# A change to a kernel

A Trainium2 kernel in Tile for eight cores. Each change is traced through the code before it is run; then its result is given, and at the end why.

## The inputs

From the reference program:

~~~python
D_MODEL = 1024
BATCH = 1
SEQ = 1024
DEPTH = 1
N_META = 16
BLOCK = 128
WINDOW = 128
N_PAD = BLOCK - N_META
ROPE_THETA = 10000.0
SWA_HEADS = 8
SWA_KV_HEADS = 2
SWA_HEAD_DIM = 64
MLA_HEADS = 4
MLA_Q_RANK = 256
MLA_KV_RANK = 256
MLA_NOPE_DIM = 128
MLA_ROPE_DIM = 64
MLA_V_DIM = 128
SWA_Q_COLS = SWA_HEADS * SWA_HEAD_DIM
SWA_KV_COLS = SWA_KV_HEADS * SWA_HEAD_DIM
MLA_OUT_COLS = MLA_HEADS * MLA_V_DIM
D_MIX = SWA_Q_COLS + MLA_OUT_COLS
IN_SPLITS = (SWA_Q_COLS, SWA_Q_COLS + SWA_KV_COLS, SWA_Q_COLS + 2 * SWA_KV_COLS,
             SWA_Q_COLS + 2 * SWA_KV_COLS + MLA_Q_RANK,
             SWA_Q_COLS + 2 * SWA_KV_COLS + MLA_Q_RANK + MLA_KV_RANK)
IN_COLS = SWA_Q_COLS + 2 * SWA_KV_COLS + MLA_Q_RANK + MLA_KV_RANK + MLA_ROPE_DIM
N_GROUPS = 4
EXPERTS_PER_GROUP = 8
N_EXPERTS = N_GROUPS * EXPERTS_PER_GROUP
TOP_K = 2
D_EXPERT = 256
LN_EPS = 1e-5
RMS_EPS = 1e-6
ALPHA = (2.0 * DEPTH) ** 0.25
BETA = (8.0 * DEPTH) ** -0.25
NEG = -1e30
~~~

The reference program's inputs, by name, type and shape, before any split over the cores:

~~~text
x: bfloat16 [1, 1024, 1024]
meta_tokens: bfloat16 [16, 1024]
ln_in_g: bfloat16 [1024]
ln_in_b: bfloat16 [1024]
w_in: bfloat16 [1, 1024, 1344]
swa_sinks: bfloat16 [1, 8]
mla_q_norm_g: bfloat16 [1, 256]
mla_w_uq: bfloat16 [1, 256, 768]
mla_kv_norm_g: bfloat16 [1, 256]
mla_w_ukv: bfloat16 [1, 256, 1024]
swa_out_norm_g: bfloat16 [1, 512]
mla_out_norm_g: bfloat16 [1, 512]
w_o: bfloat16 [1, 1024, 1024]
ln1_g: bfloat16 [1, 1024]
ln1_b: bfloat16 [1, 1024]
moe_w_group: bfloat16 [1, 1024, 4]
moe_b_group: bfloat16 [1, 4]
moe_w_router: bfloat16 [1, 1024, 32]
moe_b_router: bfloat16 [1, 32]
moe_w_gate: bfloat16 [1, 32, 1024, 256]
moe_w_up: bfloat16 [1, 32, 1024, 256]
moe_w_down: bfloat16 [1, 32, 256, 1024]
ln2_g: bfloat16 [1, 1024]
ln2_b: bfloat16 [1, 1024]
~~~

## The kernel

This version passes the check below. Parts that the changes do not touch are left out, as marked.

~~~python
import math
import numpy as np
import ml_dtypes
from contextlib import ExitStack
from concourse import mybir
import concourse.bass as bass
from concourse.libnrt import CoreAddress, get_dma_mask_from_physical
from concourse.replica_groups import logical_to_physical_core_id
BF = mybir.dt.bfloat16
F32 = mybir.dt.float32
U32 = mybir.dt.uint32
OP = mybir.AluOpType
AF = mybir.ActivationFunctionType
AX = mybir.AxisListType
G = [list(range(8))]
C8 = ("core_a", "core_b", "hbm")
ALPHA = 2.0 ** 0.25
AH = 1.1875
LN_EPS = 1e-5
RMS_EPS = 1e-6
NEG = -1e30
CAP = 128
NROW = 8 * CAP
NK = NROW // 128
NT = 5
ACT_ONEHOT = (3,)
def input_shard_spec():
    return {
        "x": (None, C8, None),
        "moe_w_gate": (None, C8, None, None),
        "moe_w_up": (None, C8, None, None),
        "moe_w_down": (None, C8, None, None),
    }
def _tables():
    inv = 10000.0 ** (-np.arange(0, 64, 2, dtype=np.float32) / 64)
    i = np.arange(128)
    sc = np.float32(192 ** -0.5)
    def cs(pos):
        a = pos.astype(np.float32)[:, None] * inv[None, :]
        return np.cos(a).astype(np.float32), np.sin(a).astype(np.float32)
    cm, sm = cs(np.arange(16))
# ... lines 42 to 45 left out
    for r in range(8):
# ... lines 47 to 61 left out
        if r == 0:
            j = np.arange(128)
            prev = (j[None, :] < 16) & (j[None, :] + 112 > i[:, None])
        else:
            prev = i[None, :] > i[:, None]
        own = i[None, :] <= i[:, None]
# ... lines 68 to 88 left out
def send_to(arm, home, src=None):
    node = arm.node_id_4 if arm is not None else 0
    to = logical_to_physical_core_id(home, node)
    me = int(arm) % 128 if arm is not None else logical_to_physical_core_id(src, node)
    return CoreAddress.from_physical(to), get_dma_mask_from_physical(me, to)
def kernel(tc, ins, outs):
    nc = tc.nc
    V, S, P, T, SY = nc.vector, nc.scalar, nc.gpsimd, nc.tensor, nc.sync
# ... lines 97 to 102 left out
    with es:
        p1 = es.enter_context(tc.tile_pool(name="p1", bufs=1))
        p3 = es.enter_context(tc.tile_pool(name="p3", bufs=2))
        p2 = es.enter_context(tc.tile_pool(name="p2", bufs=2))
        psb = es.enter_context(tc.tile_pool(name="psb", bufs=2, space=bass.MemoryType.PSUM))
        pss = es.enter_context(tc.tile_pool(name="pss", bufs=4, space=bass.MemoryType.PSUM))
        dp = es.enter_context(tc.tile_pool(name="dp", bufs=1, space=bass.MemoryType.DRAM))
# ... lines 110 to 113 left out
        def t(shape, dt, name):
            if name in shared:
                return p1.tile(shape, dt, name=name, tag=shared[name])
            if name in ("h1p", "t1", "h2p", "t2", "lnx_xh", "hres2", "xr"):
                return p3.tile(shape, dt, name=name, tag="w4")
            return p1.tile(shape, dt, name=name)
        def big():
            return psb.tile([128, 1024], F32, tag="big", name="big")
        def sm():
            return pss.tile([128, 512], F32, tag="sm", name="sm")
        def smb():
            return pss.tile([128, 1024], BF, tag="sm", name="smb")
        ET = mybir.EngineType
        with tc.manual_schedule(engines={ET.PE, ET.DVE, ET.Activation, ET.Pool, ET.SP}):
# ... lines 128 to 141 left out
            def row(n):
                return ins[n][:] if len(ins[n].shape) == 1 else ins[n][0]
            def vec_load(dst, rows, base, eng):
                o = 0
                for n, k in rows:
                    eng.dma_start(dst[o:o + k, :], row(n).rearrange("(k p) -> k p", p=128))
                    voff[n] = base + o
                    o += k
# ... lines 150 to 172 left out
            def rows_bc(dst, n):
                SY.dma_start(dst, row(n).unsqueeze(0).to_broadcast([128, dst.shape[1]]))
# ... lines 175 to 214 left out
            def vec_T(src, n, b):
                vps = smb()
                T.transpose(vps[:, 0:n], src[:], ident[0:n, 0:n])
                V.tensor_copy(vT[:, b:b + n], vps[:, 0:n])
            def vcol(n, k):
                return vT[:, voff[n] + k:voff[n] + k + 1]
            def rsqrt(out, in_ap, mul, eps, n):
                tmp = p2.tile([128, 1], F32, tag="rs_tmp", name="rs_tmp")
                k = 0 if eps == LN_EPS else 1
                S.activation(tmp[0:n], in_ap, AF.Sqrt, bias=epst[0:n, k:k + 1], scale=mul)
                V.reciprocal(out, tmp[0:n])
            def ln_stats(src, n, nm, st=None):
                if st is None:
                    st = t([128, 2, 6], F32, nm + "_st")
                    for k in range(2):
                        V.bn_stats(st[0:n, k], src[0:n, k * 512:(k + 1) * 512])
                mv = t([128, 2], F32, nm + "_mv")
                V.bn_aggr(mv[0:n], st[0:n])
                r = t([128, 1], F32, nm + "_r")
                rsqrt(r[0:n], mv[0:n, 1:2], 1.0, LN_EPS, n)
                return mv, r
            hT = t([128, 2, 8, 144], BF, "hT")
            XC, MC = slice(0, 128), slice(128, 144)
            def ln_scale(src, n, nm, mv, r):
                xh = t([n, 1024], F32, nm + "_xh")
                for i in range(2):
                    V.tensor_scalar(xh[:, i * 512:(i + 1) * 512], src[:, i * 512:(i + 1) * 512], mv[0:n, 0:1], r[0:n],
                                    OP.subtract, OP.mult)
                return xh
            def nat(ps, cols, n, lo, w, split=2, part=None, ks=(0, 8)):
                last = split * 8 - 1
                for i in range(split * 8):
                    if (part is None or i // 8 == part) and ks[0] <= i % 8 < ks[1]:
                        T.matmul(ps[0:n, 0:w], hT[:, i // 8, i % 8, cols], w_in[:, i % 8, lo:lo + w], start=(i == 0), stop=(i == last))
                return ps
            def rope_nat(src, n, H, c_, s_, tag):
                ta = p2.tile([128, H, 2, 32], F32, tag="wa", name=tag + "a")
                tb = p2.tile([128, H, 2, 32], F32, tag="wb", name=tag + "b")
                sv = src.rearrange("p (h t c) -> p h t c", t=2, c=32)
                cb_ = c_.unsqueeze(1).unsqueeze(1).to_broadcast([n, H, 2, 32])
                sb_ = s_.unsqueeze(1).to_broadcast([n, H, 32])
                V.tensor_tensor(ta[0:n], sv, cb_, OP.mult)
                V.scalar_tensor_tensor(tb[0:n, :, 0], sv[:, :, 1], -1.0, sb_, OP.mult, OP.mult)
                V.tensor_tensor(tb[0:n, :, 1], sv[:, :, 0], sb_, OP.mult)
                return ta, tb
            PP = t([128, 4 * 1152 + 4 * 9 * 128], BF, "PP")
# ... lines 261 to 264 left out
            def ssq_of(ps, n, w, tag):
                junk = p2.tile([128, 512], BF, tag="sg", name="junk")
                ssq = t([128, 1], F32, tag + "_ssq")
                S.activation(junk[0:n, 0:w], ps, AF.Square, accum_out=ssq[0:n])
                rr = t([128, 1], F32, tag + "_rr")
                rsqrt(rr[0:n], ssq[0:n], 1.0 / w, RMS_EPS, n)
                return rr
            def ssq_part(ps, w, tag):
                junk = p2.tile([128, 512], BF, tag="sg", name="junk")
                ssq = t([128, 2], F32, tag + "_ss2")
                S.activation(junk[:, 0:w], ps, AF.Square, accum_out=ssq[:, 0:1])
                S.activation(ssq[:, 1:2], ssq[:, 0:1], AF.Sqrt, bias=epst[:, 1:2], scale=1.0 / w)
                return ssq[:, 1:2]
# ... lines 278 to 285 left out
            def fill(n, w=512):
                for _ in range(n):
                    T.matmul(fd[:, 0:w], zt[:, 0:128], zt[:, 0:w], start=True, stop=True, skip_group_check=True)
# ... lines 289 to 310 left out
            GRP = [(V, 0, 4), (V, 4, 5), (S, 5, 8)]
            NV = 5
# ... lines 313 to 322 left out
            def h_part(dst):
                for (eng, a, b), ps in zip(GRP, lnT):
                    for k in range(a, b):
                        src = ps[:, (k - a) * 128:(k - a + 1) * 128]
                        if eng is V:
                            V.tensor_scalar(dst[:, k], src, vcol("ln_in_g", k), vcol("ln_in_b", k), OP.mult, OP.add)
                        else:
                            S.activation(dst[:, k], src, AF.Identity, bias=vcol("ln_in_b", k), scale=vcol("ln_in_g", k))
            h_part(hT[:, 0, :, XC])
# ... lines 332 to 367 left out
            def ka_rope(dst, c):
                V.tensor_tensor(ka1[:, c], kar[:, c], cosT[:, c], OP.mult)
                V.tensor_tensor(ka2[:, c], pr[:, c], sinT[:, c], OP.mult)
                V.tensor_tensor(dst, ka1[:, c], ka2[:, c], OP.add)
# ... lines 372 to 383 left out
            cqn = p2.tile([128, 256], F32, tag="sg", name="cqn")
# ... lines 385 to 408 left out
            SC = 192 ** -0.5
# ... lines 410 to 413 left out
            def q_nope(a):
                qn = sm()
                for h in range(2):
                    for i in range(4):
                        T.matmul(qn[:, h * 128:(h + 1) * 128], w_uq[:, i % 2, (2 * a + h) * 192:(2 * a + h) * 192 + 128], cqT[:, i // 2, i % 2],
                                 start=(i == 0), stop=(i == 3))
                qns.append(qn[:, 0:256].rearrange("p (h q) -> p h q", h=2))
                S.copy(qnT[:, 0, 2 * a:2 * a + 2], qns[a])
            def q_nope_lo(a):
                hh = slice(2 * a, 2 * a + 2)
                V.tensor_tensor(qnT[:, 1, hh], qns[a], qnT[:, 0, hh], OP.subtract)
# ... lines 425 to 448 left out
            def q_lat(k):
                for h in range(4):
                    for i in range(2):
                        T.matmul(qls[k][:, h * 128:(h + 1) * 128], wukT[:, h, k], qnT[:, i, h], start=(i == 0), stop=(i == 1))
# ... lines 453 to 462 left out
            def swa_q_mm(k0, k1):
                for k in range(k0, k1):
                    T.matmul(qps, hT[:, 0, k, XC], w_in[:, k, 0:512], start=(k == 0), stop=(k == 7))
# ... lines 466 to 470 left out
            def meta_rows():
                rmk_j = p2.tile([128, 512], BF, tag="sg", name="junk")
                S.activation(rmk_j[0:16, 0:256], mkv[0:16, 0:256], AF.Square, accum_out=rmk[0:16, 0:1])
                P.tensor_scalar(rmk[0:16, 1:2], rmk[0:16, 0:1], 1.0 / 256, RMS_EPS, OP.mult, OP.add)
                P.tensor_tensor(rmk[0:16, 0:1], rmk[0:16, 1:2], mhalf[0:16], OP.pow)
                ta, tb = rope_nat(mkv[0:16, 320:384], 16, 1, cosM, sinM, "kr")
                V.tensor_tensor(krm[0:16, 0:64], ta[0:16].rearrange("p h t c -> p h (t c)"), tb[0:16].rearrange("p h t c -> p h (t c)"), OP.add)
                S.activation(meta_kv[0:16], mkv[0:16, 0:256], AF.Copy, scale=rmk[0:16, 0:1])
                S.copy(every[0:16, 0, 768:896], mkv[0:16, 384:512])
                ka_rope(every[:, 0, 640:656], MC)
                S.activation(act0[:], epst[:, 0:1], AF.Exp)
# ... lines 482 to 488 left out
            def meta_T():
                tpm = smb()
                for c, src in enumerate((meta_kv[:, 0:128], meta_kv[:, 128:256], krm)):
                    T.transpose(tpm[:, c * 128:(c + 1) * 128], src, ident)
                V.tensor_copy(meta_kvT[:], tpm[:, 0:384].rearrange("p (c q) -> p c q", q=128)[:, :, 0:16])
            def meta_scores():
                mps = sm()
                mpss.append(mps)
                for h in range(4):
                    o_ = mps[:, h * 16:(h + 1) * 16]
                    T.matmul(o_, qlT[:, 0, h], meta_kvT[:, 0], start=True, stop=False)
                    T.matmul(o_, qlT[:, 1, h], meta_kvT[:, 1], start=False, stop=False)
                    T.matmul(o_, qrT[:, h], meta_kvT[:, 2], start=False, stop=True)
            def meta_max():
                mps = mpss[0]
                V.tensor_copy(msc[:].rearrange("p h k -> p (h k)"), mps[:, 0:64])
                V.tensor_reduce(mmax[:], msc[:], axis=AX.X, op=OP.max)
# ... lines 506 to 509 left out
            def swa_q_rope():
                ta, tb = rope_nat(qps, 128, 8, cosA, sinA, "qa")
                qab.append((ta, tb))
            def swa_qas():
                ta, tb = qab[0]
                V.tensor_tensor(qas[:].rearrange("p m a c -> p a m c"), ta[:].rearrange("p (a m) t c -> p a m (t c)", a=2),
                                tb[:].rearrange("p (a m) t c -> p a m (t c)", a=2), OP.add)
            def swa_prev():
                V.tensor_copy(pkv, every[:, bass.ds(vpid, 1), 640:896].rearrange("p o c -> p (o c)"))
            def swa_qT():
                tp = smb()
                for m in range(4):
                    T.transpose(tp[:, m * 128:(m + 1) * 128], qas[:, m].rearrange("p a c -> p (a c)"), ident)
                V.tensor_copy(qaz[0:64, 0].rearrange("p m q -> p (m q)"), tp[0:64, 0:512])
                S.copy(qaz[64:128, 1].rearrange("p m q -> p (m q)"), tp[64:128, 0:512])
# ... lines 525 to 529 left out
            HS = [slice(0, 4), slice(4, 8)]
            def swa_scores(gq):
                sps = big()
                sv = sps[:].rearrange("p (h k) -> p h k", k=256)
                for i in range(2):
                    T.matmul(sv[:, 2 * i:2 * i + 2], ident, smask[:, 0:256].unsqueeze(1).to_broadcast([128, 2, 256]), start=True, stop=False,
                             skip_group_check=True)
                for m in range(4):
                    T.matmul(sv[:, m].rearrange("p (b k) -> p b k", b=2), qaz[:, gq, m], own_prev, start=False, stop=True,
                             skip_group_check=True)
                return sv
            def swa_max(gq, sv):
                hs = HS[gq]
                V.tensor_reduce(smax[:, hs], sv, axis=AX.X, op=OP.max)
                V.tensor_tensor(smax[:, hs], smax[:, hs], sinkb[:, hs], OP.max)
                V.tensor_scalar(nsm[:, hs], smax[:, hs], -1.0, None, OP.mult)
            def swa_exp(gq, sv):
                for m in range(4):
                    h = 4 * gq + m
                    S.activation(Psw[:, h], sv[:, m], AF.Exp, bias=nsm[:, h:h + 1], accum_out=ssum[:, h:h + 1])
            def swa_pT(gq, copy=V.tensor_copy):
                tp = smb()
                for m in range(4):
                    h = 4 * gq + m
                    for b in range(2):
                        j = m * 2 + b
                        T.transpose(tp[:, j * 128:(j + 1) * 128], Psw[:, h, b * 128:(b + 1) * 128], ident)
                copy(PswT[:, HS[gq]].rearrange("p h b q -> p (h b q)"), tp[:])
            def swa_pv(gq):
                for m in range(4):
                    h = 4 * gq + m
                    T.matmul(oa[gq][:, m * 64:(m + 1) * 64], PswT[:, h, 0], va_own[:, 64 * gq:64 * gq + 64], start=True, stop=False)
                    T.matmul(oa[gq][:, m * 64:(m + 1) * 64], PswT[:, h, 1], pkv[:, 128 + 64 * gq:192 + 64 * gq], start=False, stop=True)
# ... lines 563 to 567 left out
            def m_scores(h, mid=None):
                sp = big()
                for w, c in ((qlT[:, 0, h], 256), (qrT[:, h], 512), (qlT[:, 1, h], 384)):
                    for n in range(2):
                        T.matmul(sp[:, n * 512:(n + 1) * 512], w, ev[:, 4 * n:4 * n + 4, c:c + 128], start=(c == 256), stop=False,
                                 skip_group_check=True)
                if mid:
                    mid()
                T.matmul(sp[:, bass.ds(ppid * 128, 128)], ident, smask[:, 0:128], start=False, stop=True, skip_group_check=True)
                return sp
            def m_reduce(h, sp):
                V.tensor_reduce(mx[:, h:h + 1], sp[:], axis=AX.X, op=OP.max)
            def m_max(h, sp):
                m_reduce(h, sp)
                m_exp(h, sp)
            def m_exp(h, sp):
                V.tensor_scalar(nmx[:, h:h + 1], mx[:, h:h + 1], mmax[:, h:h + 1], -1.0, OP.max, OP.mult)
                S.activation(Pm[:, h, 0:1024], sp[:], AF.Exp, bias=nmx[:, h:h + 1], accum_out=msum[:, h, 0:1])
                S.activation(Pm[:, h, 1024:1040], msc[:, h], AF.Exp, bias=nmx[:, h:h + 1], accum_out=msum[:, h, 1:2])
            def m_pT(h, copy=V.tensor_copy):
                tp = smb()
                for j in range(8):
                    T.transpose(tp[:, j * 128:(j + 1) * 128], Pm[:, h, j * 128:(j + 1) * 128], ident)
                tpm_ = smb()
                T.transpose(tpm_[:, 0:128], Pm[:, h, 1024:1152], ident)
                copy(PmT[:, h, 0:8].rearrange("p j q -> p (j q)"), tp[:])
                copy(PmT[:, h, 8], tpm_[:, 0:128])
            def m_pv(h):
                olp = sm()
                for c in range(2):
                    o_ = olp[:, c * 128:(c + 1) * 128]
                    for j in range(8):
                        T.matmul(o_, ev[:, j, c * 128:(c + 1) * 128], PmT[:, h, j], start=(j == 0), stop=False)
                    T.matmul(o_, meta_kv[:, c * 128:(c + 1) * 128], PmT[:, h, 8], start=False, stop=True)
                return olp
# ... lines 603 to 607 left out
            def ob_out(h, olp):
                V.tensor_copy(olT[:, h].rearrange("p c q -> p (c q)"), olp[:, 0:256])
                V.tensor_tensor(ms1[:, h:h + 1], msum[:, h, 0:1], msum[:, h, 1:2], OP.add)
                V.reciprocal(mrec[:, h:h + 1], ms1[:, h:h + 1])
            def ob_mm(h):
                obp = sm()
                for c in range(2):
                    T.matmul(obp[:, 0:128], olT[:, h, c], w_uv[:, c, h], start=(c == 0), stop=(c == 1))
                return obp
            def ob_norm(h, obp, eng=V):
                if eng is V:
                    V.tensor_scalar(obb[:, h], obp[:, 0:128], mrec[:, h:h + 1], None, OP.mult)
                else:
                    S.activation(obb[:, h], obp[:, 0:128], AF.Copy, scale=mrec[:, h:h + 1])
            def ob_sq(h):
                junk = p2.tile([128, 512], BF, tag="sg", name="junk")
                S.activation(junk[:, 0:128], obb[:, h], AF.Square, accum_out=ssb[:, h:h + 1])
            def ob_T(h, eng=V):
                tp = smb()
                T.transpose(tp[:, 0:128], obb[:, h], ident)
                if eng is V:
                    V.tensor_scalar(obT[:, h], tp[:, 0:128], vT[:, 24 + h:25 + h], None, OP.mult)
                else:
                    S.activation(obT[:, h], tp[:, 0:128], AF.Copy, scale=vT[:, 24 + h:25 + h])
            def o_mm(ps, oT, k, k0, start, stop):
                for n in range(2):
                    T.matmul(ps[n], oT[:, k], w_o[:, k0 + k, H2[n]], start=start, stop=stop)
# ... lines 635 to 643 left out
            hall = dp.tile([1024, 1024], BF, name="hall")
# ... lines 645 to 653 left out
            def w_load(e, parts=(0, 1, 2)):
                for i in parts:
                    d, n = ((wg, "gate"), (wu, "up"), (wd, "down"))[i]
                    SY.dma_start(d[:, e], ins["moe_w_" + n][0, e].rearrange("(k p) c -> p k c", p=128))
# ... lines 658 to 661 left out
            ypack = dp.tile([NROW, 1024], BF, name="ypack")
            ypack2 = dp.tile([NROW, 1024], BF, name="ypack2")
            ydr = dp.tile([NROW, 1024], BF, name="ydr")
            def clear(dst):
                SY.dma_start(dst[:].rearrange("(z p) f -> p z f", p=128), zt[:].unsqueeze(1).to_broadcast([128, NK, 1024]))
# ... lines 667 to 687 left out
            m_max(1, sp1)
            m_pT(0, S.copy)
            swa_q_rope()
            swa_qas()
            sp2 = m_scores(2)
            m_pT(1, S.copy)
            m_max(2, sp2)
            swa_prev()
            swa_qT()
            for c in range(2):
                V.tensor_scalar(w_uv[:, c], w_ukv[:, c].rearrange("p (h c) -> p h c", c=256)[:, :, 128:256],
                                vT[:, gkv + c:gkv + c + 1], None, OP.mult)
            olp = m_pv(0)
            ob_out(0, olp)
            sp3 = m_scores(3)
            m_pT(2, S.copy)
            m_max(3, sp3)
            olp = m_pv(1)
            ob_out(1, olp)
            sw0 = swa_scores(0)
            swa_max(0, sw0)
            m_pT(3, S.copy)
            swa_exp(0, sw0)
            sw1 = swa_scores(1)
            swa_max(1, sw1)
            sk = t([128, 8], F32, "sk")
            V.tensor_tensor(sk[:], sinkb, smax[:], OP.subtract)
            swa_exp(1, sw1)
            S.activation(sk[:], sk[:], AF.Exp)
            S.activation(act0[:], epst[:, 0:1], AF.Sqrt)
            obp0, obp1 = ob_mm(0), ob_mm(1)
            ob_norm(0, obp0)
            ob_norm(1, obp1)
            olp = m_pv(2)
            ob_out(2, olp)
            ob_T(0)
            ob_T(1)
            olp = m_pv(3)
            swa_pT(0)
            ob_out(3, olp)
            mpb_ = big()
            mpb = [mpb_[:, H2[n]] for n in range(2)]
            o_mm(mpb, obT, 0, 4, True, False)
            obp2 = ob_mm(2)
            ob_norm(2, obp2, S)
            swa_pT(1)
            ob_sq(0)
            ob_sq(1)
            ob_sq(2)
            oaT = t([128, 4, 128], BF, "oa_oT")
            oab = t([128, 8, 64], BF, "oab")
            oaf = oab[:].rearrange("p h c -> p (h c)")
            srec = t([128, 8], F32, "srec")
            oa = [sm()[:, 0:256], sm()[:, 0:256]]
            def oa_norm(gq):
                hs = HS[gq]
                V.tensor_tensor(oab[:, hs], oa[gq].rearrange("p (h c) -> p h c", c=64),
                                srec[:, hs].unsqueeze(2).to_broadcast([128, 4, 64]), OP.mult)
            def oa_T(gq):
                tp = smb()
                for k in range(2):
                    T.transpose(tp[:, k * 128:(k + 1) * 128], oaf[:, (2 * gq + k) * 128:(2 * gq + k + 1) * 128], ident)
                V.tensor_scalar(oaT[:, 2 * gq], tp[:, 0:128], vT[:, 20 + 2 * gq:21 + 2 * gq], None, OP.mult)
                S.activation(oaT[:, 2 * gq + 1], tp[:, 128:256], AF.Copy, scale=vT[:, 21 + 2 * gq:22 + 2 * gq])
            swa_pv(0)
            V.tensor_tensor(ssum[:], ssum[:], sk[:], OP.add)
            V.reciprocal(srec[:], ssum[:])
            oa_norm(0)
            o_mm(mpb, obT, 1, 4, False, False)
            obp3 = ob_mm(3)
            ob_norm(3, obp3, S)
            ob_T(2, S)
            ob_sq(3)
            swa_pv(1)
            oa_norm(1)
            o_mm(mpb, obT, 2, 4, False, False)
            ob_T(3)
            oa_T(0)
            rra = ssq_of(oaf, 128, 512, "oa")
            sb3 = t([128, 1], F32, "sb3")
            V.tensor_reduce(sb3[:], ssb[:], axis=AX.X, op=OP.add)
            rrb = t([128, 1], F32, "rrb")
            rsqrt(rrb[:], sb3[:], 1.0 / 512, RMS_EPS, 128)
            o_mm(mpb, obT, 3, 4, False, True)
            oa_T(1)
            mpa_ = big()
            mpa = [mpa_[:, H2[n]] for n in range(2)]
            o_mm(mpa, oaT, 0, 0, True, False)
            o_mm(mpa, oaT, 1, 0, False, False)
            hres2 = t([128, 1024], F32, "hres2")
            for n in range(2):
                V.scalar_tensor_tensor(hres2[:, H2[n]], mpb[n], rrb[:], hA[:, H2[n]], OP.mult, OP.add)
            for n in range(2):
                for k in (2, 3):
                    T.matmul(mpa[n], oaT[:, k], w_o[:, k, H2[n]], start=False, stop=(k == 3))
            t1 = t([128, 1024], F32, "t1")
            fd1 = big()
            for _ in range(4):
                T.matmul(fd1[:, 0:512], zt[:, 0:128], zt[:, 0:512], start=True, stop=True, skip_group_check=True)
            h1p = t([128, 1024], F32, "h1p")
            hs1 = t([128, 8], F32, "hs1")
            hq2 = p2.tile([128, 512], BF, tag="sg", name="hq2")
            for i in range(2):
                V.scalar_tensor_tensor(h1p[:, H2[i]], mpa[i], rra[:], hres2[:, H2[i]], OP.mult, OP.add, accum_out=hs1[:, i:i + 1])
                S.activation(hq2[:], h1p[:, H2[i]], AF.Square, accum_out=hs1[:, 2 + i:3 + i])
            m1 = hs1[:, 4:5]
            V.tensor_scalar(m1, hs1[:, 0:1], hs1[:, 1:2], 1.0 / 1024, OP.add, OP.mult)
            nm1 = hs1[:, 7:8]
            V.tensor_scalar(nm1, m1, -1.0, None, OP.mult)
            S.activation(t1[:, H2[1]], h1p[:, H2[1]], AF.Identity, bias=nm1)
            P.tensor_tensor(t1[:, H2[1]], t1[:, H2[1]], g1[:, H2[1]], OP.mult)
            V.tensor_tensor(hs1[:, 5:6], m1, nm1, OP.mult)
            V.scalar_tensor_tensor(t1[:, 0:256], h1p[:, 0:256], m1, g1[:, 0:256], OP.subtract, OP.mult)
            V.tensor_scalar(hs1[:, 6:7], hs1[:, 2:3], hs1[:, 3:4], 1.0 / 1024, OP.add, OP.mult)
            V.tensor_scalar(hs1[:, 6:7], hs1[:, 6:7], hs1[:, 5:6], 0.0, OP.add, OP.max)
            S.activation(hs1[:, 6:7], hs1[:, 6:7], AF.Sqrt, bias=epst[:, 0:1])
            V.scalar_tensor_tensor(t1[:, 256:512], h1p[:, 256:512], m1, g1[:, 256:512], OP.subtract, OP.mult)
            r1 = t([128, 1], F32, "ln1_r")
            V.reciprocal(r1[:], hs1[:, 6:7])
            for _ in range(5):
                T.matmul(fd1[:, 0:512], zt[:, 0:128], hq2[:], start=True, stop=True, skip_group_check=True)
            xn1 = t([128, 1024], BF, "xn1")
            for i in range(2):
                V.scalar_tensor_tensor(xn1[:, H2[i]], t1[:, H2[i]], r1[:], b1[:, H2[i]], OP.mult, OP.add)
            def transposed(dst, src, act_only=False):
                for i in range(2):
                    tp = smb()
                    for k in range(4):
                        kk = 4 * i + k
                        T.transpose(tp[:, k * 128:(k + 1) * 128], src[:, kk * 128:(kk + 1) * 128], ident)
                    d = dst[:, 4 * i:4 * i + 4].rearrange("p k q -> p (k q)")
                    if i and not act_only:
                        V.tensor_copy(d, tp[:, 0:512])
                    else:
                        S.copy(d, tp[:, 0:512])
            rt = t([128, 2], F32, "rt")
            cc.remote_dma_broadcast_einops(hall[0:512], xn1[0:64], remote_sem=cc.sems[0], repeat="R p f -> S (R p) f")
            h1T = t([128, 8, 128], BF, "h1T")
            transposed(h1T, xn1)
            lps = sm()
            T.matmul(lps[:, 0:40], ones[0:1], rb16[:], start=True, stop=False, skip_group_check=True)
            lg, le = lps[:, 0:8], lps[:, 8:40]
            for k in range(8):
                T.matmul(lps[:, 0:40], h1T[:, k], w_r[:, k], start=False, stop=(k == 7), skip_group_check=True)
            fd2 = big()
            def warm5(n):
                for _ in range(n):
                    T.matmul(fd2[:, 0:512], zt[:, 0:128], zt[:, 0:512], start=True, stop=True, skip_group_check=True)
            warm5(5)
            gm8 = t([128, 8], F32, "gm8")
            V.max(gm8[:], lg)
            gi8 = t([128, 8], U32, "gi8")
            V.max_index(gi8[:], gm8[:], lg)
            ing = t([128, 32], F32, "ing")
            pen = t([128, 4], F32, "pen")
            V.tensor_tensor(pen[:], iota128[:, 0:4], gi8[:, 0:1].to_broadcast([128, 4]), OP.not_equal)
            V.scalar_tensor_tensor(ing[:].rearrange("p (g e) -> p g e", e=8), pen[:].unsqueeze(2).to_broadcast([128, 4, 8]), -3e38,
                                   le.rearrange("p (g e) -> p g e", e=8), OP.mult, OP.add)
            em8 = t([128, 8], F32, "em8")
            V.max(em8[:], ing[:])
            ei8 = t([128, 8], U32, "ei8")
            V.max_index(ei8[:], em8[:], ing[:])
            cc.remote_dma_broadcast_einops(route[:], ei8[:, 0:2], remote_sem=cc.sems[1], repeat="R p f -> S p R f")
            cc.remote_dma_broadcast_einops(hall[512:1024], xn1[64:128], remote_sem=cc.sems[2], repeat="R p f -> S (R p) f")
            cc.wait_inc(cc.sems[1], 16, acquire=[route[:]])
            cc.wait_inc(cc.sems[0], 16, acquire=[hall[0:512]])
            cc.wait_inc(cc.sems[2], 16, acquire=[hall[512:1024]])
            ccx.__exit__(None, None, None)
            ngm = t([128, 1], F32, "ngm")
            V.tensor_scalar(ngm[:], gm8[:, 0:1], -1.0, None, OP.mult)
            gex = t([128, 4], F32, "gex")
            gsum = t([128, 1], F32, "gsum")
            S.activation(gex[:], lg[:, 0:4], AF.Exp, bias=ngm[:], accum_out=gsum[:])
            wk = t([128, 2], F32, "wk")
            d12 = t([128, 1], F32, "d12")
            V.tensor_tensor(d12[:], em8[:, 1:2], em8[:, 0:1], OP.subtract)
            S.activation(d12[:], d12[:], AF.Exp)
            den = t([128, 1], F32, "den")
            V.tensor_scalar(den[:], d12[:], 1.0, gsum[:], OP.add, OP.mult)
            V.reciprocal(wk[:, 0:1], den[:])
            V.tensor_tensor(wk[:, 1:2], wk[:, 0:1], d12[:], OP.mult)
            sd = t([128, 1], F32, "sd")
            S.activation(sd[:], den[:], AF.Silu)
            warm5(4)
            M = t([128, 8, 4], BF, "Mx")
            Mk = t([128, 2, 8, 4], F32, "Mk")
            V.tensor_tensor(Mk[:], route[:].rearrange("p r k -> p k r").unsqueeze(3).to_broadcast([128, 2, 8, 4]),
                            eloc.unsqueeze(1).unsqueeze(1).to_broadcast([128, 2, 8, 4]), OP.is_equal)
            V.tensor_tensor(M[:], Mk[:, 0], Mk[:, 1], OP.add)
            pps = sm()
            pv = pps[:, 0:32].rearrange("p (r e) -> p r e", e=4)
            T.matmul(pv, upper, M[:], start=True, stop=False, skip_group_check=True)
            for s in range(1, 8):
                T.matmul(pv[:, s:8], ones, M[:, 0:8 - s], start=False, stop=(s == 7), skip_group_check=True)
            qps_ = sm()
            qv = qps_[:, 0:32].rearrange("p (r e) -> p r e", e=4)
            T.matmul(qv, upper, M[:], start=True, stop=False, skip_group_check=True)
            for s in range(1, 4):
                T.matmul(qv[:, :, s:4], ones, M[:, :, 0:4 - s], start=False, stop=(s == 3), skip_group_check=True)
            posm = t([128, 8, 4], F32, "posm")
            V.scalar_tensor_tensor(posm[:], pv, 1.0, M[:], OP.add, OP.mult)
            V.tensor_copy(rkb[:, :, 0:4, 2], qv)
            posx = t([128, 8], F32, "posx")
            XO = t([128, NT * 2048], BF, "XO")
            Oh = XO[:, 0:NT * 1024].rearrange("p (e r q) -> p e r q", e=NT, r=8)
            xg = XO[:, NT * 1024:].rearrange("p (e f) -> p e f", e=NT)
            idxg = t([128, NT], U32, "idxg")
            idxs = t([128, NT], U32, "idxs")
            idx4 = t([128, 1], U32, "idx4")
            idxs2 = t([128, NT], U32, "idxs2")
            li = t([128, NT, 5], F32, "li")
            def onehot(e):
                pos = posm[:, :, e] if e < 4 else posx[:]
                if e in ACT_ONEHOT:
                    for r in range(8):
                        S.activation(Oh[:, e, r], iota1b, AF.Abs, bias=pos[:, r:r + 1], scale=-1.0)
                    S.activation(Oh[:, e], Oh[:, e], AF.Relu, bias=1.0, scale=-1.0)
                else:
                    for hr in (slice(0, 4), slice(4, 8)):
                        V.tensor_tensor(Oh[:, e, hr], iota1b.unsqueeze(1).to_broadcast([128, 4, 128]),
                                        pos[:, hr].unsqueeze(2).to_broadcast([128, 4, 128]), OP.is_equal)
            def warm(n):
                for _ in range(n):
                    T.matmul(fd2[:, 0:128], ident, ident, start=True, stop=True, skip_group_check=True)
            def lists(e, lp):
                for r in range(8):
                    T.matmul(lp[:, e * 5:e * 5 + 5], Oh[:, e, r], rkb[:, r, e], start=(r == 0), stop=(r == 7))
            def gather(e, lp):
                with nc.allow_low_precision("row numbers"):
                    V.tensor_reduce(idxg[:, e:e + 1], lp[:, e * 5:e * 5 + 2], axis=AX.X, op=OP.add)
                P.indirect_dma_start(out=xg[:, e], out_offset=None, in_=hall[:],
                                     in_offset=bass.IndirectOffsetOnAxis(ap=idxg[:, e:e + 1], axis=0))
            def slot_rows(es_, lp):
                ee = slice(es_[0], es_[-1] + 1, es_[1] - es_[0] if len(es_) > 1 else 1)
                V.tensor_copy(li[:, ee], lp[:, 0:25].rearrange("p (e c) -> p e c", c=5)[:, ee])
            def slot_ends(ee=slice(0, NT), second=False):
                rw = p2.tile([128, 3, NT], F32, tag="rw", name="rw")
                V.scalar_tensor_tensor(rw[:, 0, ee], li[:, ee, 4], float(CAP), li[:, ee, 2], OP.mult, OP.add)
                V.tensor_scalar(rw[:, 1, ee], li[:, ee, 3], -8192.0, 8192.0 - (CAP if second else 0), OP.mult, OP.add)
                V.tensor_scalar(rw[:, 2, ee], li[:, ee, 2], CAP - 0.5, 8192.0, OP.is_lt if second else OP.is_gt, OP.mult)
                V.tensor_tensor(rw[:, 0, ee], rw[:, 0, ee], rw[:, 1, ee], OP.add)
                V.tensor_tensor((idxs2 if second else idxs)[:, ee], rw[:, 0, ee], rw[:, 2, ee], OP.add)
            def exp_front(e):
                xT = p2.tile([128, 8, 128], BF, tag="wa", name="xT")
                transposed(xT, xg[:, e], act_only=False)
                return xT
            def exp_gu_mm(e, xT, mid=None):
                gu = big()
                gp, up = gu[:, 0:256], gu[:, 256:512]
                for w, ps in ((wg[:, e] if e < 4 else wxg, gp), (wu[:, e] if e < 4 else wxu, up)):
                    if ps is up and mid:
                        mid()
                    for f in range(2):
                        for k in range(8):
                            T.matmul(ps[:, f * 128:(f + 1) * 128], w[:, k, f * 128:(f + 1) * 128], xT[:, k],
                                     start=(k == 0), stop=(k == 7))
                return gp, up
            def exp_act(gu):
                gp, up = gu
                sg = p2.tile([128, 256], F32, tag="sg", name="sg")
                S.activation(sg[:], gp[:, 0:256], AF.Silu)
                hid = p2.tile([128, 2, 128], BF, tag="hid", name="hid")
                V.tensor_tensor(hid[:].rearrange("p f q -> p (f q)"), up[:, 0:256], sg[:], OP.mult)
                return hid
            scatters = []
            def scatter(dst, idx, ysb, cols=(slice(0, 1024),)):
                return [P.indirect_dma_start(out=dst[:], out_offset=bass.IndirectOffsetOnAxis(ap=idx, axis=0), in_=ysb[:, c],
                                             in_offset=None, bounds_check=NROW - 1, oob_is_err=False) for c in cols]
            def exp_down(e, hid, to=(0,), spare=False):
                ed = wd[:, e] if e < 4 else wxd
                ysb = t([128, 1024], BF, "ysbx") if spare else p2.tile([128, 1024], BF, tag="wb", name="ysb") if e < 4 else gin
                yps = [sm(), sm()]
                for n in range(2):
                    for f in range(2):
                        T.matmul(yps[n][:], hid[:, f], ed[:, f, H2[n]], start=(f == 0), stop=(f == 1))
                V.tensor_copy(ysb[:, H2[0]], yps[0][:])
                S.copy(ysb[:, H2[1]], yps[1][:])
                if e == 4 and not spare:
                    return ysb
                send(e, ysb, to)
            def send(e, ysb, to=(0,), idx=None):
                for b in to:
                    for i_ in scatter((ypack, ypack2)[b], (idxs, idxs2)[b][:, e:e + 1] if idx is None else idx, ysb,
                                      ):
                        if to == (0,):
                            for prev in scatters:
                                tc.declare_no_dep(i_.ins, prev.ins, reason="rows of different pairs")
                            scatters.append(i_)
            def extra_ranks():
                V.tensor_tensor(jr4[:], rkb[:, :, 0:4, 2], exoh[:].unsqueeze(1).to_broadcast([128, 8, 4]), OP.mult)
                with nc.allow_low_precision("ranks are small integers"):
                    V.tensor_reduce(rkb[:, :, 4, 2], jr4[:], axis=AX.X, op=OP.add)
            def extra_pos(off):
                V.tensor_tensor(jx[:], posm[:], exoh[:].unsqueeze(1).to_broadcast([128, 8, 4]), OP.mult)
                V.tensor_reduce(posx[:], jx[:], axis=AX.X, op=OP.add)
                V.tensor_scalar(posx[:], posx[:], off, None, OP.add)
            def wx_load(ex):
                exr = V.value_load(ex, min_val=0, max_val=3)
                for dst, src in ((wxg, wg), (wxu, wu), (wxd, wd)):
                    V.tensor_copy(dst, src[:, bass.ds(exr, 1)].rearrange("p o k c -> p (o k) c"))
            Ms = t([128, 4], F32, "Ms")
            Msb = t([128, 4], BF, "Msb")
            cnt = t([128, 4], F32, "cnt")
            jx = t([128, 8, 4], F32, "jx")
            jr4 = t([128, 8, 4], F32, "jr4")
            ov8 = t([128, 8], F32, "ov8")
            exi = t([128, 8], U32, "exi")
            exf = t([128, 1], F32, "exf")
            exoh = t([128, 4], F32, "exoh")
            flags = t([128, 2], U32, "flags")
            wx = t([128, 6144], BF, "wx")
            wxg = wx[:, 0:2048].rearrange("p (k c) -> p k c", k=8)
            wxu = wx[:, 2048:4096].rearrange("p (k c) -> p k c", k=8)
            wxd = wx[:, 4096:6144].rearrange("p (k c) -> p k c", k=2)
            lpA = sm()
            lpB = sm()
            warm5(3)
            onehot(0)
            onehot(3)
            lists(0, lpA)
            warm(12)
            gather(0, lpA)
            onehot(1)
            lists(1, lpB)
            warm(12)
            gather(1, lpB)
            onehot(2)
            lists(2, lpA)
            gather(2, lpA)
            lists(3, lpB)
            warm(2)
            gather(3, lpB)
            P.tensor_copy(wg[0:1, 3, 0, 0:1], xg[0:1, 3, 0:1])
            w_load(3)
            V.tensor_reduce(Ms[:], M[:].rearrange("p r e -> p e r"), axis=AX.X, op=OP.add)
            V.tensor_copy(Msb[:], Ms[:])
            xT = exp_front(0)
            cps = lpB[:, 64:68]
            T.matmul(cps[:, 0:4], ones, Msb[:], start=True, stop=True)
            V.tensor_scalar(ov[:, 0:4], cps[:, 0:4], 128.5, None, OP.is_gt)
            V.max(ov8[:], ov[:])
            V.max_index(exi[:], ov8[:], ov[:])
            V.tensor_copy(cnt[:], cps[:, 0:4])
            V.tensor_copy(exf[:], exi[:, 0:1])
            V.tensor_scalar(exoh[:], iota128[:, 0:4], exf[:], None, OP.is_equal)
            extra_pos(-128.0)
            extra_ranks()
            xTs = []
            gu = exp_gu_mm(0, xT, lambda: xTs.append(exp_front(1)))
            xT = xTs[0]
            onehot(4)
            hid = exp_act(gu)
            def fifth():
                lists(4, lpA)
                gather(4, lpA)
            gu = exp_gu_mm(1, xT, fifth)
            rows_bc(g2, "ln2_g")
            rows_bc(b2, "ln2_b")
            slot_rows((0, 2, 4), lpA)
            slot_rows((1, 3), lpB)
            slot_ends()
            xT = exp_front(2)
            h2_ = exp_act(gu)
            exp_down(0, hid)
            hid = h2_
            V.tensor_copy(rt[:], ei8[:, 0:2])
            e32 = t([128, 2, 32], F32, "e32")
            for k in range(2):
                V.tensor_scalar(e32[:, k], iota128[:, 0:32], rt[:, k:k + 1], None, OP.is_equal)
            Mo = t([128, 8, 4], BF, "Mo")
            V.tensor_tensor(Mo[:].rearrange("p c e -> p (c e)"), e32[:, 0], e32[:, 1], OP.add)
            ru = t([128, 16], U32, "ru")
            V.tensor_copy(ru[:], route[:].rearrange("p r k -> p (r k)"))
            V.tensor_scalar(ru[:], ru[:], 2, None, OP.logical_shift_right)
            rcf = t([128, 8, 2], F32, "rcf")
            V.tensor_copy(rcf[:].rearrange("p r k -> p (r k)"), ru[:])
            oc = t([128, 8, 2, 8], BF, "oc")
            V.tensor_tensor(oc[:], rcf[:].unsqueeze(3).to_broadcast([128, 8, 2, 8]),
                            iota128[:, 0:8].unsqueeze(1).unsqueeze(1).to_broadcast([128, 8, 2, 8]), OP.is_equal)
            gu = exp_gu_mm(2, xT)
            rps = sm()
            rv = rps[:, 0:32].rearrange("p (c e) -> p c e", e=4)
            T.matmul(rv, upper, Mo[:], start=True, stop=False, skip_group_check=True)
            for s in range(1, 4):
                T.matmul(rv[:, :, s:4], ones, Mo[:, :, 0:4 - s], start=False, stop=(s == 3), skip_group_check=True)
            rowv = t([128, 8, 4], F32, "rowv")
            V.scalar_tensor_tensor(rowv[:], iota128[:, 0:8].unsqueeze(2).to_broadcast([128, 8, 4]), float(CAP), rv, OP.mult, OP.add)
            rowx = t([128, 8, 4], F32, "rowx")
            V.tensor_scalar(rowx[:], rv, CAP - 0.5, float(NROW - CAP), OP.is_gt, OP.mult)
            V.tensor_tensor(rowv[:], rowv[:], rowx[:], OP.add)
            rk = t([128, 2], F32, "rk")
            jr = t([128, 2, 32], F32, "jr")
            V.tensor_tensor(jr[:], e32[:], rowv[:].rearrange("p c e -> p (c e)").unsqueeze(1).to_broadcast([128, 2, 32]), OP.mult)
            V.tensor_reduce(rk[:], jr[:], axis=AX.X, op=OP.add)
            xT = exp_front(3)
            h2_ = exp_act(gu)
            exp_down(1, hid)
            hid = h2_
            ocp = sm()
            for k in range(2):
                T.matmul(ocp[:, 0:64].rearrange("p (r c) -> p r c", c=8), ones, oc[:, :, k], start=(k == 0), stop=(k == 1))
            Qn = t([128, NROW], BF, "Qn")
            q0 = t([128, NROW], BF, "q0")
            V.tensor_scalar(q0[:], iotaR, rk[:, 0:1], wk[:, 0:1], OP.is_equal, OP.mult)
            ocm = t([128, 1], F32, "ocm")
            V.tensor_reduce(ocm[:], ocp[:, 0:64], axis=AX.X, op=OP.max)
            wx_load(exi[0:1, 0:1])
            gu = exp_gu_mm(3, xT)
            xT = exp_front(4)
            h2_ = exp_act(gu)
            exp_down(2, hid)
            hid = h2_
            nec = t([128, 4, 7], F32, "nec")
            V.tensor_tensor(nec[:], cnt[:].unsqueeze(2).to_broadcast([128, 4, 7]),
                            tile_thr[:].unsqueeze(1).to_broadcast([128, 4, 7]), OP.is_gt)
            ne = t([128, 4], F32, "ne")
            V.tensor_reduce(ne[:], nec[:], axis=AX.X, op=OP.add)
            nes = t([128, 2], F32, "nes")
            V.tensor_reduce(nes[:, 0:1], ne[:], axis=AX.X, op=OP.add)
            V.tensor_scalar(nes[:, 1:2], ocm[:], CAP + 0.5, 64.0, OP.is_gt, OP.mult)
            V.tensor_copy(flags[:, 0:1], nes[:, 0:1])
            V.tensor_tensor(flags[:, 1:2], nes[:, 0:1], nes[:, 1:2], OP.add)
            V.tensor_scalar(Qn[:], iotaR, rk[:, 1:2], wk[:, 1:2], OP.is_equal, OP.mult)
            gu = exp_gu_mm(4, xT)
            h2_ = exp_act(gu)
            exp_down(3, hid)
            hid = h2_
            idA = t([128, 2, 128], BF, "idA")
            for i, a in enumerate((AH, ALPHA - AH)):
                S.mul(idA[:, i], ident, a)
            QT = t([128, NK, 128], BF, "QT")
            def q_T():
                tp = smb()
                for k in range(NK):
                    T.transpose(tp[:, k * 128:(k + 1) * 128], Qn[:, k * 128:(k + 1) * 128], ident)
                return tp
            fl = nc.values_load(flags[0:1, 1:2], min_val=0, max_val=127)
            ysb4 = exp_down(4, hid)
            V.tensor_copy(idx4[:], idxs[:, 4:5])
            V.tensor_tensor(Qn[:], Qn[:], q0[:], OP.add)
            tq = q_T()
            V.tensor_copy(QT[:].rearrange("p k q -> p (k q)"), tq[:, 0:NROW])
            fd3 = big()
            for _ in range(8):
                T.matmul(fd3[:, 0:512], zt[:, 0:128], zt[:, 0:512], start=True, stop=True, skip_group_check=True)
            with tc.If(fl > 1):
                nx = nc.values_load(flags[0:1, 0:1], min_val=0, max_val=31)
                with tc.If(fl > 63):
                    clear(ypack2)
                    slot_ends(second=True)
                    for e in range(NT):
                        exp_down(e, exp_act(exp_gu_mm(e, exp_front(e))), (1,), True)
                cum = t([128, 4], F32, "cum")
                V.tensor_copy(cum[:], ne[:])
                for e in range(1, 4):
                    V.tensor_tensor(cum[:, e:e + 1], cum[:, e - 1:e], ne[:, e:e + 1], OP.add)
                it = t([128, 1], F32, "it")
                V.memset(it[:], 1.0)
                with tc.For_i(1, nx, 1):
                    m4 = t([128, 4], F32, "m4")
                    V.tensor_scalar(m4[:], cum[:], it[:], None, OP.is_le)
                    V.tensor_reduce(exf[:], m4[:], axis=AX.X, op=OP.add)
                    V.tensor_copy(exi[:, 0:1], exf[:])
                    V.tensor_scalar(exoh[:], iota128[:, 0:4], exf[:], None, OP.is_equal)
                    V.tensor_tensor(m4[:], m4[:], ne[:], OP.mult)
                    off = t([128, 1], F32, "off")
                    V.tensor_reduce(off[:], m4[:], axis=AX.X, op=OP.add)
                    V.tensor_tensor(off[:], off[:], it[:], OP.subtract)
                    V.tensor_scalar(off[:], off[:], 128.0, -128.0, OP.mult, OP.add)
                    V.tensor_scalar(it[:], it[:], 1.0, None, OP.add)
                    extra_pos(off[:])
                    wx_load(exi[0:1, 0:1])
                    lpx = sm()
                    extra_ranks()
                    onehot(4)
                    lists(4, lpx)
                    gather(4, lpx)
                    slot_rows([4], lpx)
                    slot_ends(slice(4, 5))
                    slot_ends(slice(4, 5), True)
                    exp_down(4, exp_act(exp_gu_mm(4, exp_front(4))), (0, 1), True)
                with tc.If(fl > 63):
                    with tc.collective(replica_groups=G, shared_outs=[ydr[:]], sems=1) as cc:
                        cc.remote_dma_broadcast_einops(ydr[:], ypack2[:], remote_sem=cc.sems[0], rearrange="R (S p) f -> S (R p) f")
                        cc.wait_inc(cc.sems[0], 16, acquire=[ydr[:]])
                    yx = XO[:, 0:8192].rearrange("p (k f) -> p k f", k=NK)
                    SY.dma_start(yx, ydr[:].rearrange("(k p) f -> p k f", p=128))
                    rk2 = t([128, 2], F32, "rk2")
                    V.tensor_scalar(rk2[:], rk[:], -float(NROW), None, OP.add)
                    V.tensor_scalar(q0[:], iotaR, rk2[:, 0:1], wk[:, 0:1], OP.is_equal, OP.mult)
                    V.tensor_scalar(Qn[:], iotaR, rk2[:, 1:2], wk[:, 1:2], OP.is_equal, OP.mult)
                    V.tensor_tensor(Qn[:], Qn[:], q0[:], OP.add)
                    QT2 = t([128, NK, 128], BF, "QT2")
                    V.tensor_copy(QT2[:].rearrange("p k q -> p (k q)"), q_T()[:, 0:NROW])
                    for n in range(2):
                        fp = sm()
                        for k in range(NK):
                            T.matmul(fp[:], QT2[:, k], yx[:, k, H2[n]], start=(k == 0), stop=(k == NK - 1))
                        V.scalar_tensor_tensor(xn1[:, H2[n]], fp[:], 1.0 / ALPHA, xn1[:, H2[n]], OP.mult, OP.add)
            st2 = t([128, 4, 6], F32, "st2")
            S.activation(act0[:], epst[:, 0:1], AF.Sqrt)
            yrec = t([128, NK * 1024], BF, "yrec")
            yrec0 = yrec[:, 0:NK * 512].rearrange("p (k f) -> p k f", k=NK)
            yrec1 = yrec[:, NK * 512:].rearrange("p (n k f) -> p n k f", n=2, k=NK)
            yq = [yrec0[:, :, 0:256], yrec0[:, :, 256:512], yrec1[:, 0], yrec1[:, 1]]
            send(4, ysb4, idx=idx4[:])
            with tc.collective(replica_groups=G, shared_outs=[yrec[:]], sems=3) as cc:
                go = t([128, 512], BF, "go")
                P.memset(go[:], 0.0)
                dm = big()
                for _ in range(4):
                    T.matmul(dm[:, 0:512], ident, go[:], start=True, stop=True, skip_group_check=True)
                hq = [sm()[:, 0:256] for n in range(4)]
                for n in range(4):
                    for i in range(2):
                        T.matmul(hq[n], idA[:, i], xn1[:, n * 256:(n + 1) * 256], start=(i == 0), stop=False, skip_group_check=True)
                a2a = ((yrec0, ypack[:, 0:512]), (yrec1[:, 0], ypack[:, 512:768]), (yrec1[:, 1], ypack[:, 768:1024]))
                for n, (dst, src) in enumerate(a2a):
                    cc.remote_dma_broadcast_einops(dst, src, remote_sem=cc.sems[n], rearrange="R (S p) f -> S p R f")
                for n, (dst, src) in enumerate(a2a):
                    cc.wait_inc(cc.sems[n], 16, acquire=[dst])
            for n in range(4):
                for k in range(NK):
# ... lines 1211 to 1238 left out
~~~

## The check

Each version is built for the chip and then run in the instruction-level simulator with its race detector on. The run must end, and the outputs must be finite and agree with the reference within bounds. A version can fail by a data race, a semaphore race, a deadlock, NaN or inf, wrong values, a read of memory that it has not written, or a refusal by the build. The simulator fills memory that was never written with NaN and refuses most reads of bytes that still belong to an earlier tile. Tile gives a tile its slot at its first write; tiles of one tag take their slots in the order in which the code first writes them, while other ready work may be reordered; a deadlock over slots is found when the kernel is built.

## Change 1, to the kernel above

~~~diff
--- before.py
+++ after.py
@@ -885,7 +885,8 @@
             for s in range(1, 4):
                 T.matmul(qv[:, :, s:4], ones, M[:, :, 0:4 - s], start=False, stop=(s == 3), skip_group_check=True)
             posm = t([128, 8, 4], F32, "posm")
-            V.scalar_tensor_tensor(posm[:], pv, 1.0, M[:], OP.add, OP.mult)
+            posb = t([128, 8, 4], BF, "posb")
+            V.scalar_tensor_tensor(posb[:], pv, 1.0, M[:], OP.add, OP.mult)
             V.tensor_copy(rkb[:, :, 0:4, 2], qv)
             posx = t([128, 8], F32, "posx")
             XO = t([128, NT * 2048], BF, "XO")
@@ -897,7 +898,7 @@
             idxs2 = t([128, NT], U32, "idxs2")
             li = t([128, NT, 5], F32, "li")
             def onehot(e):
-                pos = posm[:, :, e] if e < 4 else posx[:]
+                pos = posx[:] if e == 4 else posm[:, :, e] if e in ACT_ONEHOT else posb[:, :, e]
                 if e in ACT_ONEHOT:
                     for r in range(8):
                         S.activation(Oh[:, e, r], iota1b, AF.Abs, bias=pos[:, r:r + 1], scale=-1.0)
@@ -1003,6 +1004,7 @@
             lpB = sm()
             warm5(3)
             onehot(0)
+            V.scalar_tensor_tensor(posm[:], pv, 1.0, M[:], OP.add, OP.mult)
             onehot(3)
             lists(0, lpA)
             warm(12)
~~~

### Trace

1. The diff, hunk by hunk.
 - Hunk 1: a new SBUF tile `posb`, [128, 8, 4] BF from pool p1, takes the result of `(pv + 1) * M` where `posm` (F32) took it. It reads PSUM tile `pps`, tag "sm".
 - Hunk 2: in `onehot`, `pos` becomes `posx` for e == 4, `posm` for e in `ACT_ONEHOT` = (3,), and `posb` otherwise.
 - Hunk 3: `posm` is written by the same formula after `onehot(0)` and before `onehot(3)`.

2. Legality of the new write. `V.scalar_tensor_tensor(posb[:], pv, 1.0, M[:], OP.add, OP.mult)` has one PSUM input (pv), one SBUF input (M, BF) and an SBUF output. Per the Trainium skill's PSUM page, VectorE may take one tensor input from PSUM, and there is only one here. Is a BF output refused as low precision? `xn1` (BF) is written by the same kind of instruction without a guard, while the printed `allow_low_precision` blocks surround `tensor_reduce`. This is elementwise, with no accumulation and no `accum_out`. It is legal.

3. Does bf16 spoil the positions? VectorE computes in fp32 and rounds on writing. `posm` holds 0 where M = 0, else pv + 1, a count within at most 1024 tokens. bf16 has 8 significant bits, so integers up to 256 are exact. First trip: 0+1 = 1. Middle: 64 is exact. Slot limit: 128 is exact. Overflow: 129 stays 129. Above 256, 257 rounds to 256 or 258 and 1023 to 1024. The comparison is `is_equal` against `iota1b`, a 128-long row, by its use slots 1 to 128 (its fill is left out). No rounded value above 256 can fall to 128 or less, so every match is the same as with F32.

4. Do later passes need exact large positions? `extra_pos` reads `posm[:]`, still F32, adds -128 or `off`, and writes `posx`. A position of 300 stays 300 there, giving 172. `onehot(4)` selects `posx[:]` because the conditional tests e == 4 first, including inside the `For_i`. Nothing reads `posb` beyond `onehot` 0, 1, 2.

5. Who writes each buffer before its first read?
 - `onehot(0)`, `onehot(1)`, `onehot(2)` read `posb`, written in hunk 1, earlier on DVE.
 - `onehot(3)` reads `posm[:, :, 3]` on ACT as `bias=pos[:, r:r + 1]`, r = 0 to 7. The new write stands just above `onehot(3)`, so Tile records the DVE-to-ACT dependency and emits the wait.
 - `extra_pos(-128.0)` comes much later.
 The bias stays an F32 [128,1] column.

6. Does the delayed read of `pv` lose its PSUM slot? Tag "sm" has 4 bufs. First writes run: two `smb` from `transposed`, `lps`, `pps`, `qps_`, then `lpA` at `lists(0)`, `lpB` at `lists(1)`. Tiles take 1, 2, 3, 4, then `qps_` reuses the first transpose's slot, `lpA` the second's, and `lpB` that of `lps`, whose last printed read is the `gex` activation. The slot of `pps` is wanted next by the `exp_front(0)` transposes, after `posm` is written. Any reuse must wait for that read.

7. Can that wait cycle? `posm` on DVE waits only for the `pv` matmuls, finished before `posb`. `lists(0, lpA)` on PE waits for `onehot(0)` on DVE, which precedes `posm`. The later transposes wait for DVE, which waits for nothing of theirs. No edge returns.

8. Bank conflict? During the `posm` read, PE may run the `warm5` matmuls into `fd2`, a "big" tile, and the first "sm" write after is to `lpA`, in another bank. `pps` has its own bank, and its group has ended with `stop=(s == 7)`. Nothing else touches it.

9. Operand form in `onehot`. `tensor_tensor` now takes `posb[:, hr, e]` broadcast over 128 with step 0: element step 4 of bf16, 2-byte aligned, output `Oh` in BF. Mixed or equal dtypes are both handled by fp32 conversion; the step-0 innermost run merely denies a packed mode. Both inputs start at partition 0 as far as printed (the base of `iota1b` is left out and unchanged).

10. Space and names. `posb` adds 64 bytes per partition. The total cannot be formed; the growth is small. The `shared` mapping is left out; no printed tile carries the name `posb`.

11. Weighing. No fault was found. The riskiest access is the late read of `pv` for `posm`; it is closed by its place above `onehot(3)` and before the first write that would reuse the slot. The bf16 risk is closed by exactness up to 256 against a 128-slot row. The forecast is a pass.

Verdict before the run: it passes the check (chance of passing: 90 in 100).

### Result

The version passed the check.

## Why change 1 passed

A near version read memory that it had not written, or went out of bounds:

~~~text
concourse.bass_interp.WorkerFailure: Worker process crashed during simulation: 1 (exit code 1), 2 (exit code 1), 3 (exit code 1), 4 (exit code 1), 5 (exit code 1), 6 (exit code 1), 7 (exit code 1), 8 (exit code 1)
Worker 1 raised RuntimeError: Attempt to read data for sbuf tensor posm_1080 (id: 140) accessed memory that's uninitialized
(The other workers' errors are in this exception's `raised`, and on stderr.)
~~~

From that version to this one:

~~~diff
--- before.py
+++ after.py
@@ -1005,9 +1005,9 @@
             warm5(3)
             onehot(0)
+            V.scalar_tensor_tensor(posm[:], pv, 1.0, M[:], OP.add, OP.mult)
             onehot(3)
             lists(0, lpA)
             warm(12)
             gather(0, lpA)
-            V.scalar_tensor_tensor(posm[:], pv, 1.0, M[:], OP.add, OP.mult)
             onehot(1)
             lists(1, lpB)
~~~

The place where this could most easily have broken is the split of one tile into two. `posb` feeds `onehot(0)`, `onehot(1)` and `onehot(2)`, but `ACT_ONEHOT = (3,)` sends `onehot(3)` to `posm[:, :, e]`, read on the Scalar engine as `bias=pos[:, r:r + 1]`. What keeps it right is that `V.scalar_tensor_tensor(posm[:], pv, 1.0, M[:], OP.add, OP.mult)` stands above `onehot(3)`. Tile records a dependency only on a write already traced, so the Scalar engine then waits for the Vector engine's write.

In the near version that write stands after `gather(0, lpA)`, below `onehot(3)`. The read is traced with no earlier writer, and the run reports that sbuf tensor `posm_1080` "accessed memory that's uninitialized". The message does not name the reading instruction, but the bias read in `onehot(3)` is the only read of `posm` between the line that makes the tile and that late write, and no line between them is left out.

The deciding rule, that memory is written before it is read, comes from the check and the message. The second risk, rounding in `posb`, closes by arithmetic: bf16 is exact up to 256, larger counts round to 256 or more, and `iota1b` is used as a row of 128 slot numbers. Its fill is left out.

On a chip. No chip run of this version is shown, and a pass in the simulator leaves that open.

The trace in hindsight. Step 5 decided it: it set the `posm` write above `onehot(3)` against its read as bias.

Step 6 holds on a recount: with four buffers the two transposes, `lps` and `pps` take slots one to four, `qps_`, `lpA` and `lpB` take the first, second and third again, and one of the `exp_front(0)` transposes takes that of `pps`.

Steps 3 and 9 lean on `iota1b`, whose fill is left out. The pass settles for the simulator the doubts on legality, space and slots.

To carry over. When a change splits one tile into two copies for different readers, list the readers of each copy through every conditional and check that each copy's write stands above its first reader in program order; for a bf16 copy of counts, check that rounded values cannot reach the compared range.
